# A change to a kernel

A Trainium2 kernel in raw Bass for eight cores. Each change is traced through the code before it is run; then its result is given, and at the end why.

## The inputs

From the reference program:

~~~python
D_MODEL = 1024
BATCH = 16
SEQ = 256
DEPTH = 1
DEC_BATCH = 2
DEC_SEQ = 1024
PAST_LEN = 512
GRID_W = 64
GLA_HEADS = 4
GLA_DK = 64
GLA_DV = 128
GLA_QK = GLA_HEADS * GLA_DK
GLA_WIDTH = GLA_HEADS * GLA_DV
GLA_GATE_RANK = 16
GLA_GATE_TEMP = 16.0
GLA_CHUNK = 64
DIFF_HEADS = 4
DIFF_DH = 64
DIFF_DV = 2 * DIFF_DH
DIFF_QK = DIFF_HEADS * 2 * DIFF_DH
DIFF_WIDTH = DIFF_HEADS * DIFF_DV
MIX_WIDTH = GLA_WIDTH + DIFF_WIDTH
ROPE_PAIRS = DIFF_DH // 4
ROPE_BASE = 10000.0
Q_BLOCK = 128
EPS = 1e-6
PROJ_SIZES = (GLA_QK, GLA_QK, GLA_WIDTH, GLA_GATE_RANK, GLA_GATE_RANK, DIFF_QK, DIFF_QK, DIFF_WIDTH, MIX_WIDTH)
PROJ_WIDTH = 3616
def setup_inputs(seed: int = 0) -> dict:
    key = jax.random.key(seed)
    ks = jax.random.split(key, 19)
    def nrm(k, shape, s):
        return s * jax.random.normal(k, shape, jnp.float32)
    return {
        'x_prompt': nrm(ks[0], (BATCH, SEQ, D_MODEL), 1.0),
        'x_sample': nrm(ks[1], (DEC_BATCH, DEC_SEQ, D_MODEL), 1.0),
        'cache_diff_k': nrm(ks[2], (DEC_BATCH, DEPTH, PAST_LEN, DIFF_HEADS, 2, DIFF_DH), 1.0),
        'cache_diff_v': nrm(ks[3], (DEC_BATCH, DEPTH, PAST_LEN, DIFF_HEADS, DIFF_DV), 1.0),
        'state_gla_fwd': nrm(ks[4], (DEC_BATCH, DEPTH, GLA_HEADS, GLA_DK, GLA_DV), 1.0),
        'state_gla_bwd': nrm(ks[5], (DEC_BATCH, DEPTH, GLA_HEADS, GLA_DK, GLA_DV), 1.0),
        'c': nrm(ks[6], (DEC_BATCH, D_MODEL), 1.0),
        'c_ctx': nrm(ks[7], (D_MODEL,), 1.0),
        'norm_gain': 1.0 + nrm(ks[8], (DEPTH, D_MODEL), 0.02),
        'w_mod': nrm(ks[9], (DEPTH, D_MODEL, 3 * D_MODEL), D_MODEL ** -0.5),
        'b_mod': nrm(ks[10], (DEPTH, 3 * D_MODEL), 0.02),
        'w_in': nrm(ks[11], (DEPTH, D_MODEL, PROJ_WIDTH), D_MODEL ** -0.5),
        'w_gla_alpha': nrm(ks[12], (DEPTH, 2, GLA_GATE_RANK, GLA_QK), GLA_GATE_RANK ** -0.5),
        'b_gla_alpha': 1.0 + nrm(ks[13], (DEPTH, 2, GLA_QK), 0.5),
        'diff_lambda': nrm(ks[14], (DEPTH, 4, DIFF_DH), 0.1),
        'gla_head_gain': 1.0 + nrm(ks[15], (DEPTH, GLA_DV), 0.02),
        'diff_head_gain': 1.0 + nrm(ks[16], (DEPTH, DIFF_DV), 0.02),
        'w_out': nrm(ks[17], (DEPTH, MIX_WIDTH, D_MODEL), MIX_WIDTH ** -0.5),
        'final_gain': 1.0 + nrm(ks[18], (D_MODEL,), 0.02),
    }
~~~

## The kernel

This version passes the check below. Parts that the changes do not touch are left out, as marked.

~~~python
import math
from contextlib import ExitStack
import numpy as np
import concourse.bass as bass
import concourse.mybir as mybir
from concourse.bass_utils import run_bass_kernel_spmd
F32 = mybir.dt.float32
BF16 = mybir.dt.bfloat16
AF = mybir.ActivationFunctionType
ALU = mybir.AluOpType
AX = mybir.AxisListType
N_CORES = 8
D = 1024
EPS = 1e-6
NTOK = 1536
NTILE = 12
PROJ = 3616
LAM_INIT = 0.2
SCALE_GLA = 0.125
SCALE_ATT = 0.125
C_LF01, C_LB01, C_LF16, C_LB16, C_MSF16, C_MSB16, C_ID, C_R, C_ONES, C_ONES16 = [i * 128 for i in range(10)]
C_TM = 10 * 128
NCONST = 10 * 128 + 4
M_DIR, M_DIR16, M_LR, M_SAME = 0, 6, 12, 16
NMASK = 16 + 3 * 128
SAME = {(0, 1): 0, (0, 2): 1, (1, 2): 2}
ARENA_BYTES = 207 * 1024
class Region:
    def __init__(self, arena, base, end):
        self.arena, self.base, self.cur, self.end = arena, base, base, end
    def take(self, shape, dt):
        per = 4 if dt == F32 else 2
        for s in shape[1:]:
            per *= s
        start = self.cur
        self.cur = start + (per + 31) // 32 * 32
        if self.cur > self.end:
            raise RuntimeError("region too small by %d" % (self.cur - self.end))
        v = self.arena[:, start:start + per].bitcast(dt)
        if len(shape) > 2:
            names = " ".join("d%d" % n for n in range(1, len(shape)))
            v = v.rearrange("p (%s) -> p %s" % (names, names), **{"d%d" % n: shape[n] for n in range(1, len(shape) - 1)})
        return v[0:shape[0]] if shape[0] < 128 else v
class Eng:
    def __init__(self, e, own):
        self.e, self.own, self.n, self.passed = e, own, 0, {}
    def wait_ge(self, sem, value):
        if value > self.passed.get(sem.name, 0):
            self.e.wait_ge(sem, value)
            self.passed[sem.name] = value
    def step(self, ins):
        ins.then_inc(self.own, 1)
        self.n += 1
        return self.n
def spread(main, side, lead=0):
    o, done = [], 0
    for n, it in enumerate(main):
        o += it
        if n >= lead:
            want = len(side) * (n - lead + 1) // (len(main) - lead)
            for s in side[done:want]:
                o += s
            done = want
    return o
def attention_steps():
    jobs = [(ci, h, p) for ci in range(3) for h in range(4) for p in range(1 if ci < 2 else 6)]
    steps = [[("qk",) + jobs[0], ("qk",) + jobs[1]]]
    for n, job in enumerate(jobs):
        st = [("qk",) + jobs[n + 2]] if n + 2 < len(jobs) else []
        st.append(("av",) + job)
        if job[2] == (0 if job[0] < 2 else 5):
            st.append(("ap",) + job[:2])
        steps.append(st)
    return steps
def work_order():
# ... lines 76 to 78 left out
    main = [("gq", 0, 0), ("gq", 1, 0)] + [("ab", T) for T in range(4)] + [("gq", 0, 1), ("gq", 1, 1)]
# ... lines 80 to 82 left out
    for n, it in enumerate(main):
        if it[0] == "ab":
            if it[1] < 6:
                late.setdefault(n + 2, []).append(("tr", it[1]))
            if it[1] % 2:
                late.setdefault(n + 2, []).append(("lr", it[1] // 2))
        if it == ("gv", 1):
            late.setdefault(n, []).append(("sq", 2))
        if it == ("gv", 3):
            late.setdefault(n, []).extend([("st", 2), ("rs", 2), ("xn", 2)])
        if it == ("gv", 5):
            late.setdefault(n, []).append(("h", 2))
        o += [it] + late.get(n, [])
    main, pend = [], []
    for h in range(4):
        main.append([("dq", h), ("rx", "q", h, 1)] + pend)
        pend = [("rr", "q", h, 1)]
    for h in range(4):
        main.append([("dk", h), ] + pend + [("rx", "k", h, 0), ("rx", "k", h, 1)])
        pend = []
        main.append([("dp", h), ("rr", "k", h, 0), ("rr", "k", h, 1)] + ([("tk", h - 1)] if h else []))
    main.append([("tk", 3)])
    side = [[("gz", u)] for u in (6, 7, 8, 0, 1)] + [[("gw", 8)], [("gz", 2)], [("gw", 7)], [("gz", 3)], [("gw", 6)], [("od",)],
            [("gz", 4)], [("gw", 0)], [("gz", 5)], [("gw", 1)], [("gw", 2)], [("gw", 3)], [("gw", 4)], [("gw", 5)]]
    o += spread(main, side)
    main = [[("G", 0, T)] for T in range(6)] + [[("dv", T)] for T in (8, 0, 9, 1, 10, 2, 11, 3, 4, 5, 6, 7)]
    main += [[("G", 1, T)] for T in range(6)]
    def post(T, half):
        return [[("hs", T, half)], [("hs", T + 1, half)], [("hp", T, half)], [("hp", T + 1, half)], [("ot", T, half)], [("ot", T + 1, half)]]
    steps = attention_steps()
    side = [[it] for it in (("gc", 0), ("gd", 0), ("gc", 1), ("oA",), ("ga", 0), ("gA", 0), ("gc", 2), ("ga", 1), ("gc", 3), ("gd", 1), ("go", 0),
                            ("ga", 2), ("gA", 1), ("hs", 0, 0), ("gc", 4), ("hs", 1, 0), ("ga", 3), ("hp", 0, 0), ("gc", 5), ("gd", 2), ("hp", 1, 0),
                            ("go", 1), ("gA", 2), ("ot", 0, 0), ("ga", 4), ("hs", 2, 0))]
    side += [steps[0], [("ot", 1, 0)], [("hs", 3, 0)], [("ga", 5)], [("hp", 2, 0)], steps[1], [("hp", 3, 0)], [("go", 2)], steps[2],
             [("ot", 2, 0)], [("hs", 4, 0)], steps[3], [("ot", 3, 0)], [("hs", 5, 0)], steps[4], [("hp", 4, 0)], steps[5], [("hp", 5, 0)], steps[6],
             [("ot", 4, 0)], steps[7], [("ot", 5, 0)], steps[8]]
    o += spread(main, side, 1)
    o += [("mr", 4), ("mr", 5)] + [("gb", i, nb) for i in range(2) for nb in range(2)]
    ends = post(0, 1) + [[("op", 0)], [("op", 1)], [("fs", 0)], [("fs", 1)], [("fn", 0)], [("fn", 1)]]
    ends += post(2, 1) + [[("op", 2)], [("op", 3)], [("fs", 2)], [("fs", 3)], [("fn", 2)], [("fn", 3)]]
    rest = steps[9:]
    for h in range(3):
        n = 6 * h + 6
        rest[n] = rest[n] + [("hs", "s", h)]
        rest[n + 1] = rest[n + 1] + [("hp", "s", h)]
        rest[n + 3] = rest[n + 3] + [("ot", "s", h)]
    o += spread(rest, ends)
    o += [("op", 4), ("op", 5), ("hs", "s", 3), ("hp", "s", 3), ("ot", "s", 3)]
    o += [("oq", 4), ("oq", 5), ("fs", 4), ("fs", 5), ("fn", 4), ("fn", 5)]
    return o
def evacuator(it):
    k = it[0]
    if k in ("rs", "gz", "gw", "gc", "gd", "od", "gb", "ot", "qk", "dv"):
        return "A"
    if k in ("ab", "gv", "gq", "tr", "tk", "dp"):
        return "A" if it[1] % 2 else "D"
    return "D"
NBANKS = {"st": 1, "mr": 1, "md": 1, "gq": 1, "ab": 1, "tr": 1, "lr": 1, "gv": 1, "dq": 2, "rr": 1, "gb": 1, "dk": 2, "dp": 1, "tk": 1,
          "dv": 1, "G": 1, "gz": 1, "gw": 1, "gc": 1, "gd": 1, "od": 1, "gA": 2, "oA": 2, "ga": 2, "go": 2, "ot": 1, "qk": 2, "av": 2, "op": 2}
def build_program():
    nc = bass.Bass("TRN2", target_bir_lowering=False)
    def din(name, shape):
        return nc.dram_tensor(name, list(shape), F32, kind="ExternalInput").ap()
    def dout(name, shape):
        return nc.dram_tensor(name, list(shape), F32, kind="ExternalOutput").ap()
    xT_d = din("xT", [8, 128, NTOK])
    xtm_d = din("xtm", [768, D])
    cvT_d = din("cvT", [128, 8, 2])
    gainT_d = din("gainT", [128, 8])
    wmod_d = din("wmod", [D, 3 * D])
# ... lines 153 to 175 left out
    with es:
        sems = {}
        def sem(name):
            if name not in sems:
                sems[name] = es.enter_context(nc.semaphore(name))
            return sems[name]
        P, A, V, G_, S_ = [Eng(e, sem("own_" + n)) for n, e in
                           (("pe", nc.tensor), ("act", nc.scalar), ("dve", nc.vector), ("pool", nc.gpsimd), ("sp", nc.sync))]
        ORDER = work_order()
        WHERE = {it: n for n, it in enumerate(ORDER)}
        NTH = {}
        BANKS, BEFORE, EV = {}, {}, {}
# ... lines 188 to 204 left out
        def free_banks(it):
            sets = [(b,) for b in range(8)] if NBANKS[it[0]] == 1 else [(b, b + 1) for b in (0, 2, 4, 6)]
            age = {c: max(last_read(held[b]) if b in held else -1 for b in c) for c in sets}
            c = min(sets, key=lambda c_: age[c_])
            if age[c] >= WHERE[it]:
                raise RuntimeError("no bank for %s" % (it,))
            return list(c)
        for it in ORDER:
# ... lines 213 to 228 left out
        for it in ORDER:
# ... lines 230 to 242 left out
        MM = {it: (sem("mm_" + it[0]), NTH[it]) for it in ORDER if it[0] in NBANKS}
        psum = nc.alloc_psum_tensor("psb", [128, 8, 512], F32)
        banks = [psum[:, i, :] for i in range(8)]
        def psb(it, i=0):
            return banks[BANKS[it][i]]
        def psb2(it):
            return psum[:, BANKS[it][0]:BANKS[it][0] + 2, :]
        arena = nc.alloc_sbuf_tensor("arena", [128, ARENA_BYTES], mybir.dt.uint8)
# ... lines 251 to 269 left out
        rr = [z0.take([128, 4], F32) for _ in range(2)]
# ... lines 271 to 276 left out
        def zone(n):
            r = Region(arena, z0.cur, z0.cur + n)
            z0.cur += n
            if z0.cur > ARENA_BYTES:
                raise RuntimeError("arena too small by %d" % (z0.cur - ARENA_BYTES))
            return r
        def again(z, skip=0):
            return Region(arena, z.base + skip, z.end)
        z1 = zone(4 * 1536 + 4 * 3072 + 12 * 1056)
        dqT = [z1.take([128, 768], BF16) for _ in range(4)]
        dkT = z1.take([128, 4, NTOK], BF16)
# ... lines 288 to 317 left out
        E = [t.take([128, 2, 512], BF16) for _ in range(4)]
# ... lines 319 to 329 left out
        lr_tm = [z6.take([128, 32], BF16) for _ in range(NTILE)]
        t = again(z6)
        attm = [t.take([128, 4, 256], BF16) for _ in range(3)]
        ktil = [t.take([128, 2, 2, 128], BF16) for _ in range(2)]
        sxb = [t.take([128, 4, 128], BF16) for _ in range(3)]
        t = again(z6)
        oT1 = t.take([128, 6, 4, 128], BF16)
        junk3 = t.take([128, D], F32)
        z7 = zone(26 * 1024)
        xu1 = z7.take([128, 8, 512], F32)
        t = again(z7)
        rcos = t.take([128, 1024], F32)
        rsin = t.take([128, 1024], F32)
        rx = [t.take([128, 512], BF16) for _ in range(4)]
        rt1 = [t.take([128, 512], F32) for _ in range(2)]
        rt2 = [t.take([128, 512], F32) for _ in range(2)]
        dkb = [t.take([128, 512], BF16) for _ in range(2)]
        ostage = [t.take([128, 512], F32) for _ in range(2)]
        t = again(z7)
        EB = [t.take([128, 2, 256], F32) for _ in range(2)]
        EBn = [t.take([128, 2, 256], F32) for _ in range(2)]
        qtil = [t.take([128, 2, 2, 128], BF16) for _ in range(6)]
        sx = [t.take([128, 4, 128], F32) for _ in range(3)]
        s_inb = t.take([128, 4, 128], BF16)
        t = again(z7)
        od = [t.take([128, 2, 4, 128], F32) for _ in range(2)] + [od2]
        fgain = t.take([128, D], F32)
        z8 = zone(26 * 1024)
        sqb = [z8.take([128, 8, 512], BF16) for _ in range(2)]
        t = again(z8)
        e_tm = [t.take([128, 512], F32) for _ in range(2)]
        ew = [t.take([128, 512], F32) for _ in range(2)]
        l_tm = [t.take([128, 512], BF16) for _ in range(9)]
        khat = [t.take([128, 512], BF16) for _ in range(9)]
        t = again(z8)
        s_in = t.take([128, 4, 128], F32)
        oT0 = [t.take([128, 4, 128], BF16) for _ in range(6)]
        t = again(z8, 14 * 1024)
        s0 = t.take([128, 4, 128], F32)
        t = again(z8, 8 * 1024)
        gt_bc = [t.take([128, D], F32) for _ in range(2)]
        mrow_g = t.take([2, D], F32)
        bmod_g = t.take([2, D], F32)
        xu = [xu0, xu1, xu0]
        OWN = [(0, 512), (512, 256)]
        SAMPLE = [(512, 512), (1024, 512)]
        xT_v = xT_d.rearrange("k p t -> p k t")
        WJOBS = [("win", 512), ("win", 1056), ("win", 1568), ("win", 2592), ("win", 2080), ("win", 3104), ("mod", 4), ("mod", 5)]
        WAT = {j: i for i, j in enumerate(WJOBS)}
        def wslot(job):
            i = WAT[job]
            return wbuf[i % 3], sem("d_w%d" % (i % 3)), 16 * (i // 3 + 1)
        def last(kind, *start):
            return [it for it in ORDER if it[:1 + len(start)] == (kind,) + start][-1]
        WLAST = [last("gv"), last("dq"), last("dp"), last("G", 0), last("dv"), last("G", 1), last("mr"), last("mr")]
        WLAST[2] = max(last("dp"), last("dk"), key=lambda it: WHERE[it])
        JOBS = [it for it in ORDER if it[0] == "qk"]
        RX = [it for it in ORDER if it[0] == "rx"]
        POSTS = [it[1:] for it in ORDER if it[0] == "hs"]
        OPS = [it for it in ORDER if it[0] == "op" and it[1] < 4 or it[0] == "oq"]
        ONO = {it[1]: i + 1 for i, it in enumerate(OPS)}
        PNO = {p: i for i, p in enumerate(POSTS)}
        STORES = [it for it in ORDER if it[0] in ("dp", "dv") and it[1] < 4]
        SNO = {it: i for i, it in enumerate(STORES)}
        FIRST, FIRST_MID, SECOND, SECOND_MID = range(4)
        def gla_buffers_free(e):
            e.wait_ge(sem("ropeadd"), 12)
            e.wait_ge(*MM[last("rr")])
            e.wait_ge(*MM[last("tk")])
        def first_weights_done(e):
            e.wait_ge(*MM[last("ab")])
            e.wait_ge(*MM[last("tr")])
            e.wait_ge(*MM[last("lr")])
        def sums_done(e):
            for k_ in ("gw", "gc", "gd", "od", "oA", "gA"):
                e.wait_ge(*MM[last(k_)])
        def kblock(ci, h, kb):
            if ci < 2:
                T = 2 * ci + kb
            elif kb < 4:
                return ckT[h][:, kb * 128:(kb + 1) * 128], cv1[kb][:, h, 0:129]
            else:
                T = kb
            return dkT[:, h, T * 128:(T + 1) * 128], dv1[T][:, h, 0:129]
        def pe():
            def mm(out, lhsT, rhs, start, stop):
                return nc.tensor.matmul(out, lhsT=lhsT, rhs=rhs, start=start, stop=stop)
            def h_ready(blk):
                P.wait_ge(sem("hA"), 3 * (blk + 1))
                P.wait_ge(sem("hD"), 5 * (blk + 1))
            def fm(it, wb, c0, ranges):
                for kc in range(8):
                    for ri, (t0, nt) in enumerate(ranges):
                        h_ready((t0 + nt - 1) // 512)
                        ins = mm(psb(it, ri)[:, 0:nt], wb[:, kc, c0:c0 + 128], hT[t0 // 512][:, kc, t0 % 512:t0 % 512 + nt],
                                 kc == 0, kc == 7)
                ins.then_inc(MM[it][0], 1)
            def tm(it, wb, c0, n, T):
                h_ready(T // 4)
                for kc in range(8):
                    ins = mm(psb(it)[:, 0:n], hT[T // 4][:, kc, (T % 4) * 128:(T % 4 + 1) * 128], wb[:, kc, c0:c0 + n],
                             kc == 0, kc == 7)
                ins.then_inc(MM[it][0], 1)
            ident = constb[:, C_ID:C_ID + 128]
            for it in ORDER:
# ... lines 435 to 453 left out
                elif k == "md":
# ... lines 455 to 461 left out
                    ins.then_inc(MM[it][0], 1)
                elif k == "gq":
                    P.wait_ge(sem("d_wAB"), 32)
                    fm(it, wAB, it[1] * 128, OWN[it[2]:it[2] + 1])
                elif k == "ab":
                    P.wait_ge(sem("d_wAB"), 32)
                    tm(it, wAB, 256, 288, it[1])
                elif k == "tr":
                    P.wait_ge(*EV[("ab", it[1])])
                    for j in range(2):
                        ins = mm(psb(it)[:, j * 128:(j + 1) * 128], gkb[it[1] % 3][:, j * 128:(j + 1) * 128], ident, True, True)
                    ins.then_inc(MM[it][0], 1)
                elif k == "lr":
                    q = it[1]
                    for i in range(2):
                        P.wait_ge(*EV[("ab", 2 * q + i)])
                        ins = mm(psb(it)[0:32, i * 128:(i + 1) * 128], lr_tm[2 * q + i], ident, True, True)
                    ins.then_inc(MM[it][0], 1)
                elif k in ("gv", "dp", "dv", "G"):
                    c0 = {"gv": 512, "dp": 1568, "dv": 2080}.get(k) or 2592 + it[1] * 512
                    wb, s, v = wslot(("win", c0))
                    P.wait_ge(s, v)
                    tm(it, wb, 0, 512, it[-1])
                elif k in ("dq", "dk"):
                    wb, s, v = wslot(("win", 1056 if k == "dq" else 1568))
                    P.wait_ge(s, v)
                    fm(it, wb, it[1] * 128, OWN if k == "dq" else SAMPLE)
                elif k == "rr":
                    _, kind, h, ri = it
                    n = NTH[("rx",) + it[1:]]
                    nt = 256 if kind == "q" else 512
                    P.wait_ge(sem("rxA"), n)
                    mm(psb(it)[:, 0:nt], constb[:, C_R:C_R + 128], rx[(n - 1) % 4][:, 0:nt], True, True).then_inc(MM[it][0], 1)
                elif k == "gb":
                    _, i, nb = it
                    P.wait_ge(sem("selr"), 1)
                    P.wait_ge(*EV[("mr", 5)])
                    mm(psb(it), selr[:, i, :], mrow_g[0:2, nb * 512:(nb + 1) * 512], True, True).then_inc(MM[it][0], 1)
                elif k == "tk":
                    P.wait_ge(*EV[("dp", it[1])])
                    for h in range(4):
                        ins = mm(psb(it)[:, h * 128:(h + 1) * 128], dkb[it[1] % 2][:, h * 128:(h + 1) * 128], ident, True, True)
                    ins.then_inc(MM[it][0], 1)
                elif k == "gz":
                    u = it[1]
                    P.wait_ge(sem("d_wal"), 32)
                    if u < 6:
                        P.wait_ge(*EV[("lr", u // 2)])
                        P.wait_ge(sem("lrT"), 1)
                        ins = mm(psb(it), lrT[:, u * 128:(u + 1) * 128], wal, True, True)
                    else:
                        P.wait_ge(*EV[("lr", u - 3)])
                        P.wait_ge(sem("lrTo"), 3)
                        for i in range(2):
                            t0 = (u - 6) * 256 + i * 128
                            ins = mm(psb(it)[:, i * 256:(i + 1) * 256], lrTo[:, t0:t0 + 128], walo, True, True)
                    ins.then_inc(MM[it][0], 1)
                elif k == "gw":
# ... lines 520 to 536 left out
                elif k == "gc":
                    T = it[1]
# ... lines 539 to 566 left out
                elif k == "gA":
                    p_ = it[1]
                    for i in range(2):
                        P.wait_ge(sem("khat"), NTH[("gw", 2 * p_ + i)])
                        P.wait_ge(*EV[("gv", 2 * p_ + i)])
                    for second in range(2 if p_ < 2 else 1):
                        for d in range(2):
                            T = 2 * p_ + (d ^ second)
# ... lines 575 to 579 left out
                elif k == "oA":
                    for T in range(6, NTILE):
                        P.wait_ge(*EV[("gv", T)])
                    for g_ in range(3):
                        P.wait_ge(sem("khat"), NTH[("gw", 6 + g_)])
# ... lines 585 to 591 left out
                elif k == "ga":
                    T = it[1]
# ... lines 594 to 601 left out
                elif k == "go":
                    p_ = it[1]
                    P.wait_ge(sem("sxb"), p_ + 1)
                    for i in range(2):
                        T = 2 * p_ + i
                        P.wait_ge(*EV[("ga", T)])
                        for j in range(2):
                            for hp in range(2):
                                h = 2 * j + hp
                                ob = psb(it, hp)[:, (i * 2 + j) * 128:(i * 2 + j + 1) * 128]
                                for d in range(2):
                                    mm(ob, attm[T % 3][:, hp * 2 + j, d * 128:(d + 1) * 128], gv_tm[T][:, h * 128:(h + 1) * 128], d == 0, False)
                                ds = [d for d in range(2) if p_ == 2 or d != i]
                                for d in ds:
                                    sb_ = sxb[p_] if d != i else s_inb
                                    ins = mm(ob, qtil[T][hp * 64:(hp + 1) * 64, d, j, :], sb_[hp * 64:(hp + 1) * 64, d * 2 + j, :], False, d == ds[-1])
                    ins.then_inc(MM[it][0], 1)
                elif k == "ot":
                    n = PNO[it[1:]]
                    P.wait_ge(sem("ogb"), n + 1)
                    for h in range(2 if it[1] == "s" else 4):
                        ins = mm(psb(it)[:, h * 128:(h + 1) * 128], ogb[n % 2][:, h * 128:(h + 1) * 128], ident, True, True)
                    ins.then_inc(MM[it][0], 1)
                elif k == "qk":
                    _, ci, h, p = it
                    if ci < 2:
                        P.wait_ge(*EV[("tk", 2 * ci)])
                        P.wait_ge(*EV[("tk", 2 * ci + 1)])
                        P.wait_ge(sem("dqp"), 4)
                    else:
                        P.wait_ge(sem("ropeadd"), 12)
                        P.wait_ge(sem("d_ck"), 64)
                    for i in range(2):
                        kap, _ = kblock(ci, h, 2 * p + i)
                        for m in range(2):
                            ins = mm(psb(it, m)[:, i * 256:(i + 1) * 256], kap[m * 64:(m + 1) * 64, :],
                                     dqT[h][m * 64:(m + 1) * 64, ci * 256:ci * 256 + 256], True, True)
                    ins.then_inc(MM[it][0], 1)
                elif k == "av":
                    _, ci, h, p = it
                    nkb = 2 if ci < 2 else 12
                    job = ("qk",) + it[1:]
                    P.wait_ge(*EV[job])
                    P.wait_ge(sem("dv1s"), NTILE)
                    if ci == 2:
                        P.wait_ge(sem("d_cv"), 64)
                        P.wait_ge(sem("cvs"), 4)
                    es_ = E[(NTH[job] - 1) % 4]
                    for i in range(2):
                        kb = 2 * p + i
                        _, vap = kblock(ci, h, kb)
                        if ci < 2 or kb >= 4:
                            P.wait_ge(*EV[("dv", 2 * ci + kb if ci < 2 else kb)])
                        for qb in range(2):
                            for m in range(2):
# ... lines 657 to 659 left out
                elif k == "op":
                    T = it[1]
# ... lines 662 to 673 left out
                elif k == "oq":
                    T = it[1]
                    P.wait_ge(*EV[("ot", "s", 3)])
                    for nb in range(2):
                        mm(psb(("op", T), nb), oT1[:, T, 3, :], woutb[:, 7, nb * 512:(nb + 1) * 512], False, True).then_inc(sem("op_done"), 1)
        def act():
            a = nc.scalar
            A.wait_ge(sem("d_small"), 64)
            a.activation(out=cs, in_=cvT, func=AF.Silu).then_inc(sem("cs"), 1)
            for it in ORDER:
# ... lines 684 to 687 left out
                if k == "sq":
                    b = it[1]
                    if b >= 2:
                        A.wait_ge(*MM[("st", b - 2)])
                    for hf in range(2):
                        A.wait_ge(sem("d_x%d%d" % (b, hf)), 16)
                        a.activation(out=sqb[b % 2][:, hf * 4:(hf + 1) * 4, :], in_=xu[b][:, hf * 4:(hf + 1) * 4, :],
                                     func=AF.Square).then_inc(sem("sq"), 1)
                elif k == "rs":
                    b = it[1]
                    A.wait_ge(*MM[("st", b)])
                    A.wait_ge(sem("epsb"), 1)
                    a.activation(out=rs1[b % 2], in_=psb(("st", b)), func=AF.Ln, bias=epsb, scale=1.0 / D).then_inc(EV[it][0], 1)
                    A.wait_ge(*EV[it])
                    if b >= 2:
                        A.wait_ge(sem("xn"), 2 * (b - 1))
                    a.activation(out=rstd[b % 2], in_=rs1[b % 2], func=AF.Exp, scale=-0.5).then_inc(sem("rstd"), 1)
                elif k == "h":
# ... lines 706 to 709 left out
                    for kc in (0, 3, 6):
                        a.activation(out=hT[b][:, kc, :], in_=xu[b][:, kc, :], func=AF.Identity, bias=modT[:, 0, kc, ii:ii + 1],
                                     scale=aT[:, kc, ii:ii + 1]).then_inc(sem("hA"), 1)
                    if b == 2:
                        A.wait_ge(sem("lam2"), 2)
# ... lines 715 to 719 left out
                elif k == "ab" and mine:
                    T = it[1]
# ... lines 722 to 724 left out
                    if T < 6:
                        if T >= 3:
                            A.wait_ge(*MM[("tr", T - 3)])
                        ins = a.copy(out=gkb[T % 3], in_=ps[:, 0:256])
                    ins.then_inc(EV[it][0], 1)
                elif k == "tr" and mine:
                    T = it[1]
                    a.copy(out=gkT[:, :, T * 128:(T + 1) * 128], in_=psb(it)[:, 0:256].rearrange("p (j t) -> p j t", j=2)).then_inc(EV[it][0], 1)
                elif k == "gv" and mine:
                    a.copy(out=gv_tm[it[1]], in_=psb(it)).then_inc(EV[it][0], 1)
                elif k == "rx":
                    _, kind, h, ri = it
# ... lines 737 to 739 left out
                    A.wait_ge(*MM[src])
                    A.wait_ge(sem("hD"), 10)
                    if n > 4:
                        A.wait_ge(*MM[("rr",) + RX[n - 5][1:]])
                    a.copy(out=rx[(n - 1) % 4][:, 0:nt], in_=psb(src, ri)[:, 0:nt]).then_inc(sem("rxA"), 1)
                elif k == "gb":
                    _, i, nb = it
                    sums_done(A)
                    a.copy(out=gt_bc[i][:, nb * 512:(nb + 1) * 512], in_=psb(it)).then_inc(EV[it][0], 1)
                elif k in ("dp", "dv") and mine:
                    T = it[1]
                    ps = psb(it)
                    if k == "dp":
                        if T >= 2:
                            A.wait_ge(*MM[("tk", T - 2)])
                        ins = a.copy(out=dkb[T % 2], in_=ps)
                    else:
                        ins = a.copy(out=dv1[T][:, :, 0:128], in_=ps.rearrange("p (h v) -> p h v", h=4))
                    if T < 4:
                        n = SNO[it]
                        if n >= 2:
                            A.wait_ge(sem("d_os%d" % (n % 2)), 16 * (n // 2))
                        ins = a.copy(out=ostage[n % 2], in_=ps)
                    ins.then_inc(EV[it][0], 1)
                elif k == "tk" and mine:
                    T = it[1]
                    A.wait_ge(sem("hD"), 15)
                    a.copy(out=dkT[:, :, T * 128:(T + 1) * 128], in_=psb(it).rearrange("p (h t) -> p h t", h=4)).then_inc(EV[it][0], 1)
                elif k == "G":
                    _, nb, T = it
                    A.wait_ge(*MM[it])
                    a.activation(out=Gt[:, T, nb * 512:(nb + 1) * 512], in_=psb(it), func=AF.Tanh, scale=0.5).then_inc(sem("tanh"), 1)
                elif k == "gz":
                    u = it[1]
                    n = NTH[it]
                    if n > 2:
                        A.wait_ge(sem("l"), n - 2)
                    a.activation(out=e_tm[n % 2], in_=psb(it), func=AF.Exp, scale=-1.0).then_inc(EV[it][0], 1)
                    A.wait_ge(*EV[it])
                    a.activation(out=l_tm[u], in_=e_tm[n % 2], func=AF.Ln, bias=1.0, scale=1.0).then_inc(sem("l"), 1)
# ... lines 780 to 815 left out
                elif k == "ot":
                    _, T, half = it
                    pv = psb(it).rearrange("p (h t) -> p h t", h=4)
                    if T == "s":
                        a.copy(out=oT1[:, 4:6, half, :], in_=pv[:, 0:2, :]).then_inc(EV[it][0], 1)
                    elif half == 0:
                        A.wait_ge(sem("khat"), 9)
                        a.copy(out=oT0[T], in_=pv).then_inc(EV[it][0], 1)
                    else:
                        A.wait_ge(*MM[("go", 2)])
                        a.copy(out=oT1[:, T], in_=pv).then_inc(EV[it][0], 1)
                elif k == "qk":
                    n = NTH[it] - 1
# ... lines 829 to 833 left out
                elif k == "fs":
                    T = it[1]
# ... lines 836 to 842 left out
        def dve():
            v = nc.vector
            v.memset(epsb, EPS).then_inc(sem("epsb"), 1)
            for it in ORDER:
# ... lines 847 to 863 left out
                elif k == "mt":
                    V.wait_ge(*MM[("md", 3)])
                    V.wait_ge(sem("d_small"), 64)
                    v.tensor_tensor(out=modT.rearrange("p a b c -> p (a b) c"), in0=psb(("md", 0))[:, 0:32].rearrange("p (a c) -> p a c", c=2),
# ... lines 868 to 873 left out
                elif k == "h":
# ... lines 875 to 877 left out
                    for kc in (1, 2, 4, 5, 7):
                        v.tensor_scalar(out=hT[b][:, kc, :], in0=xu[b][:, kc, :], scalar1=aT[:, kc, ii:ii + 1], scalar2=modT[:, 0, kc, ii:ii + 1],
                                        op0=ALU.mult, op1=ALU.add).then_inc(sem("hD"), 1)
                    if b == 1:
                        v.memset(lrT, 1.0).then_inc(sem("lrT"), 1)
# ... lines 883 to 915 left out
                elif k == "ab" and mine:
                    T = it[1]
# ... lines 918 to 920 left out
                    if T < 6:
                        if T >= 3:
                            V.wait_ge(*MM[("tr", T - 3)])
                        ins = v.tensor_copy(out=gkb[T % 3], in_=ps[:, 0:256])
                    ins.then_inc(EV[it][0], 1)
                elif k == "tr" and mine:
                    T = it[1]
# ... lines 928 to 940 left out
                elif k == "dq":
                    h = it[1]
                    V.wait_ge(*MM[it])
                    V.wait_ge(sem("hA"), 9)
                    v.tensor_copy(out=dqT[h][:, 0:512], in_=psb(it, 0)).then_inc(sem("dqp"), 1)
                elif k == "rx":
# ... lines 947 to 952 left out
                    if n > 2:
                        V.wait_ge(sem("ropeadd"), n - 2)
                    v.tensor_tensor(out=rt1[(n - 1) % 2][:, 0:nt], in0=psb(("d" + kind, h), ri)[:, 0:nt], in1=rcos[:, c0:c0 + nt],
                                    op=ALU.mult).then_inc(EV[it][0], 1)
                elif k == "rr":
                    _, kind, h, ri = it
                    n = NTH[("rx",) + it[1:]]
                    nt = 256 if kind == "q" else 512
                    c0 = 512 * ri if kind == "k" else 0
                    if n > 2:
                        V.wait_ge(sem("ropeadd"), n - 2)
                    v.tensor_tensor(out=rt2[(n - 1) % 2][:, 0:nt], in0=psb(it)[:, 0:nt], in1=rsin[:, c0:c0 + nt], op=ALU.mult).then_inc(EV[it][0], 1)
                elif k == "dp" and mine:
                    T = it[1]
                    ps = psb(it)
                    if T >= 2:
                        V.wait_ge(*MM[("tk", T - 2)])
                    v.tensor_copy(out=dkb[T % 2], in_=ps)
                    n = SNO[it]
                    if n >= 2:
                        V.wait_ge(sem("d_os%d" % (n % 2)), 16 * (n // 2))
                    v.tensor_copy(out=ostage[n % 2], in_=ps).then_inc(EV[it][0], 1)
                elif k == "tk" and mine:
                    T = it[1]
                    V.wait_ge(sem("hA"), 9)
                    v.tensor_copy(out=dkT[:, :, T * 128:(T + 1) * 128], in_=psb(it).rearrange("p (h t) -> p h t", h=4)).then_inc(EV[it][0], 1)
                elif k == "G":
                    _, nb, T = it
                    V.wait_ge(sem("tanh"), NTH[it])
                    g_ = Gt[:, T, nb * 512:(nb + 1) * 512]
                    v.scalar_tensor_tensor(out=g_, in0=g_, scalar=1.0, in1=psb(it), op0=ALU.add, op1=ALU.mult).then_inc(EV[it][0], 1)
                elif k == "gw":
                    u = it[1]
                    V.wait_ge(*EV[it])
                    kv = gk_tm[:, u:u + 1, :].to_broadcast([128, 2, 256]) if u < 6 else gk_tm[:, 2 * u - 6:2 * u - 4, :]
                    for T in ((u,) if u < 6 else (2 * u - 6, 2 * u - 5)):
                        V.wait_ge(*EV[("ab", T)])
                    n = NTH[it]
                    v.tensor_tensor(out=khat[u].rearrange("p (a b) -> p a b", a=2), in0=kv,
                                    in1=ew[n % 2].rearrange("p (a b) -> p a b", a=2), op=ALU.mult).then_inc(sem("khat"), 1)
                elif k == "gc":
                    T = it[1]
                    V.wait_ge(*EV[it])
                    for j in range(2):
                        for ri in range(2):
                            V.wait_ge(*EV[("gq", j, ri)])
                    v.tensor_tensor(out=qtil[T], in0=gqT[:, :, T * 128:(T + 1) * 128].unsqueeze(1).to_broadcast([128, 2, 2, 128]),
                                    in1=EB[NTH[it] % 2].rearrange("p d (j t) -> p d j t", j=2), op=ALU.mult).then_inc(sem("qt"), 1)
                elif k == "ga":
                    T = it[1]
# ... lines 1003 to 1029 left out
                    def by(kind):
                        return dd[p_][:, kind, :].unsqueeze(2).to_broadcast([128, 4, 128])
# ... lines 1032 to 1079 left out
                        V.wait_ge(sem("G"), 12)
# ... lines 1081 to 1083 left out
                        V.wait_ge(sem("G"), NTH[("G", half, T)])
# ... lines 1085 to 1104 left out
                elif k == "oq" or k == "op" and it[1] < 4:
                    T = it[1]
                    n = ONO[T]
                    ii = 0 if T < 4 else 1
                    V.wait_ge(*MM[last("G")])
                    if n > 2:
                        V.wait_ge(sem("d_y%d" % (T % 2)), 16 * ((n - 1) // 2))
                    V.wait_ge(*EV[("gb", 1, 1)])
                    for nb in range(2):
                        V.wait_ge(sem("op_done"), 2 * (n - 1) + nb + 1)
# ... lines 1115 to 1120 left out
                elif k == "fn":
                    T = it[1]
# ... lines 1123 to 1125 left out
        def pool():
            p = nc.gpsimd
            def load_weights(i):
                job = WJOBS[i]
                buf, s, _ = wslot(job)
                if i >= 3:
                    G_.wait_ge(*MM[WLAST[i - 3]])
                c0 = job[1] if job[0] == "win" else job[1] * 512
                src = win_d if job[0] == "win" else wmod_d
                p.dma_start(out=buf, in_=src[:, c0:c0 + 512].rearrange("(k p) n -> p k n", p=128)).then_inc(s, 16)
            p.dma_start(out=constb, in_=const_d).then_inc(sem("d_const"), 16)
            p.dma_start(out=maskb, in_=mask_d).then_inc(sem("d_const"), 16)
# ... lines 1138 to 1148 left out
            for it in ORDER:
                k = it[0]
                if k == "rr":
# ... lines 1152 to 1156 left out
                    G_.wait_ge(*EV[("rx",) + it[1:]])
                    G_.wait_ge(sem("hA"), 9)
                    dst = dqT[h][:, 512:768] if kind == "q" else dkT[:, h, 512 + c0:1024 + c0]
                    p.tensor_tensor(out=dst, in0=rt1[(n - 1) % 2][:, 0:nt], in1=rt2[(n - 1) % 2][:, 0:nt], op=ALU.add).then_inc(sem("ropeadd"), 1)
                elif k == "gc":
                    T = it[1]
# ... lines 1163 to 1168 left out
                    if n > 2:
                        G_.wait_ge(*MM[("ga", T - 2)])
                    G_.wait_ge(*EV[("tr", 4)])
                    G_.wait_ge(*EV[("tr", 5)])
                    p.tensor_tensor(out=ktil[T % 2], in0=gkT[:, :, T * 128:(T + 1) * 128].unsqueeze(1).to_broadcast([128, 2, 2, 128]),
                                    in1=EBn[n % 2].rearrange("p d (j t) -> p d j t", j=2), op=ALU.mult).then_inc(sem("kt"), 1)
# ... lines 1175 to 1179 left out
                    p.tensor_tensor(out=g_, in0=g_, in1=hg[:, nb:nb + 1, :].to_broadcast([128, 4, 128]), op=ALU.mult).then_inc(sem("G"), 1)
# ... lines 1181 to 1190 left out
                elif k == "fs":
                    T = it[1]
# ... lines 1193 to 1213 left out
        def sp():
# ... lines 1215 to 1225 left out
            q.dma_start(out=dlam, in_=dlam_d.partition_broadcast(128)).then_inc(sem("d_dlam"), 16)
            S_.wait_ge(sem("hA"), 3)
            S_.wait_ge(sem("hD"), 5)
            for hf in range(2):
                q.dma_start(out=xu[2][:, hf * 4:(hf + 1) * 4, :], in_=xT_v[:, hf * 4:(hf + 1) * 4, 2 * 512:3 * 512]).then_inc(sem("d_x2%d" % hf), 16)
            S_.wait_ge(sem("hA"), 6)
            S_.wait_ge(sem("hD"), 10)
            q.dma_start(out=rcos, in_=cos_d).then_inc(sem("d_rope"), 16)
            q.dma_start(out=rsin, in_=sin_d).then_inc(sem("d_rope"), 16)
            for it in ORDER:
                k = it[0]
                if it in SNO:
                    T = it[1]
# ... lines 1239 to 1259 left out
                elif k == "op" and it[1] < 4:
                    T = it[1]
                    S_.wait_ge(sem("yadd"), ONO[T])
                    q.dma_start(out=xt[T % 2], in_=xtm_d[(T + 2) * 128:(T + 3) * 128, :]).then_inc(sem("d_xt%d" % (T % 2)), 16)
                elif k == "fn":
                    T = it[1]
# ... lines 1266 to 1279 left out
def _consts():
# ... lines 1281 to 1291 left out
    R = np.zeros((128, 128), np.float32)
# ... lines 1293 to 1318 left out
def make_in_maps(x_prompt, x_sample, cache_diff_k, cache_diff_v, state_gla_fwd, state_gla_bwd, c, c_ctx,
# ... lines 1320 to 1337 left out
    for j in range(N_CORES):
# ... lines 1339 to 1342 left out
        X = np.concatenate([x_prompt[2 * j], x_prompt[2 * j + 1], x_sample[b][tok]], axis=0)
# ... lines 1344 to 1355 left out
        m.update({
# ... lines 1357 to 1359 left out
            "ckT": f(np.transpose(f(cache_diff_k)[b, 0].reshape(512, 4, 128), (1, 2, 0))),
            "cv": f(f(cache_diff_v)[b, 0].reshape(512, 512)),
            "s0": f(np.stack([f(state_gla_fwd)[b, 0].reshape(2, 128, 128), f(state_gla_bwd)[b, 0].reshape(2, 128, 128)], axis=0).transpose(2, 0, 1, 3).reshape(128, 512)),
            "mask": mask, "ropecos": cos, "ropesin": sin,
        })
        maps.append(m)
    return maps
def assemble(results):
    y_prompt = np.zeros((16, 256, D), np.float32)
    y_sample = np.zeros((2, 1024, D), np.float32)
    ndk = np.zeros((16, 1, 256, 4, 2, 64), np.float32)
    ndv = np.zeros((16, 1, 256, 4, 128), np.float32)
    nsf = np.zeros((16, 1, 4, 64, 128), np.float32)
    nsb = np.zeros((16, 1, 4, 64, 128), np.float32)
    for j, res in enumerate(results):
        b, r = j // 4, j % 4
        y_prompt[2 * j:2 * j + 2] = np.asarray(res["yp"]).reshape(2, 256, D)
        y_sample[b, r * 256:(r + 1) * 256] = np.asarray(res["ys"])
        ndk[2 * j:2 * j + 2, 0] = np.asarray(res["ndk"]).reshape(2, 256, 4, 2, 64)
        ndv[2 * j:2 * j + 2, 0] = np.asarray(res["ndv"]).reshape(2, 256, 4, 128)
        ns = np.asarray(res["ns"]).reshape(2, 128, 2, 2, 128).transpose(2, 0, 3, 1, 4)
        nsf[2 * j:2 * j + 2, 0] = ns[0].reshape(2, 4, 64, 128)
        nsb[2 * j:2 * j + 2, 0] = ns[1].reshape(2, 4, 64, 128)
    return (y_prompt, y_sample, ndk, ndv, nsf, nsb)
_NC_CACHE = {}
def kernel(**inputs):
    maps = make_in_maps(**inputs)
    if "nc" not in _NC_CACHE:
        _NC_CACHE["nc"] = build_program()
    nc = _NC_CACHE["nc"]
    res = run_bass_kernel_spmd(nc, maps, core_ids=list(range(N_CORES)))
    return assemble(res.results)
~~~

## The check

Each version is built for the chip and then run in the instruction-level simulator with its race detector on. The run must end, and the outputs must be finite and agree with the reference within bounds. A version can fail by a data race, a semaphore race, a deadlock, NaN or inf, wrong values, a read of memory that it has not written, or a refusal by the build. The simulator fills memory that was never written with NaN and refuses most reads of bytes that still belong to an earlier tile.

## Change 1, to the kernel above

~~~diff
--- before.py
+++ after.py
@@ -100,8 +100,7 @@
     for h in range(4):
         main.append([("dk", h), ] + pend + [("rx", "k", h, 0), ("rx", "k", h, 1)])
         pend = []
-        main.append([("dp", h), ("rr", "k", h, 0), ("rr", "k", h, 1)] + ([("tk", h - 1)] if h else []))
-    main.append([("tk", 3)])
+        main.append([("dp", h), ("rr", "k", h, 0), ("rr", "k", h, 1)])
     side = [[("gz", u)] for u in (6, 7, 8, 0, 1)] + [[("gw", 8)], [("gz", 2)], [("gw", 7)], [("gz", 3)], [("gw", 6)], [("od",)],
             [("gz", 4)], [("gw", 0)], [("gz", 5)], [("gw", 1)], [("gw", 2)], [("gw", 3)], [("gw", 4)], [("gw", 5)]]
     o += spread(main, side)
@@ -134,10 +133,10 @@
     k = it[0]
     if k in ("rs", "gz", "gw", "gc", "gd", "od", "gb", "ot", "qk", "dv"):
         return "A"
-    if k in ("ab", "gv", "gq", "tr", "tk", "dp"):
+    if k in ("ab", "gv", "gq", "tr", "dp"):
         return "A" if it[1] % 2 else "D"
     return "D"
-NBANKS = {"st": 1, "mr": 1, "md": 1, "gq": 1, "ab": 1, "tr": 1, "lr": 1, "gv": 1, "dq": 2, "rr": 1, "gb": 1, "dk": 2, "dp": 1, "tk": 1,
+NBANKS = {"st": 1, "mr": 1, "md": 1, "gq": 1, "ab": 1, "tr": 1, "lr": 1, "gv": 1, "dq": 2, "rr": 1, "gb": 1, "dk": 2, "dp": 1,
           "dv": 1, "G": 1, "gz": 1, "gw": 1, "gc": 1, "gd": 1, "od": 1, "gA": 2, "oA": 2, "ga": 2, "go": 2, "ot": 1, "qk": 2, "av": 2, "op": 2}
 def build_program():
     nc = bass.Bass("TRN2", target_bir_lowering=False)
@@ -343,7 +342,7 @@
         rx = [t.take([128, 512], BF16) for _ in range(4)]
         rt1 = [t.take([128, 512], F32) for _ in range(2)]
         rt2 = [t.take([128, 512], F32) for _ in range(2)]
-        dkb = [t.take([128, 512], BF16) for _ in range(2)]
+        t = again(z7, 22 * 1024)
         ostage = [t.take([128, 512], F32) for _ in range(2)]
         t = again(z7)
         EB = [t.take([128, 2, 256], F32) for _ in range(2)]
@@ -373,6 +372,7 @@
         xu = [xu0, xu1, xu0]
         OWN = [(0, 512), (512, 256)]
         SAMPLE = [(512, 512), (1024, 512)]
+        PROMPTS = [(0, 512)]
         xT_v = xT_d.rearrange("k p t -> p k t")
         WJOBS = [("win", 512), ("win", 1056), ("win", 1568), ("win", 2592), ("win", 2080), ("win", 3104), ("mod", 4), ("mod", 5)]
         WAT = {j: i for i, j in enumerate(WJOBS)}
@@ -395,7 +395,6 @@
         def gla_buffers_free(e):
             e.wait_ge(sem("ropeadd"), 12)
             e.wait_ge(*MM[last("rr")])
-            e.wait_ge(*MM[last("tk")])
         def first_weights_done(e):
             e.wait_ge(*MM[last("ab")])
             e.wait_ge(*MM[last("tr")])
@@ -477,15 +476,15 @@
                         P.wait_ge(*EV[("ab", 2 * q + i)])
                         ins = mm(psb(it)[0:32, i * 128:(i + 1) * 128], lr_tm[2 * q + i], ident, True, True)
                     ins.then_inc(MM[it][0], 1)
-                elif k in ("gv", "dp", "dv", "G"):
-                    c0 = {"gv": 512, "dp": 1568, "dv": 2080}.get(k) or 2592 + it[1] * 512
+                elif k in ("gv", "dv", "G"):
+                    c0 = {"gv": 512, "dv": 2080}.get(k) or 2592 + it[1] * 512
                     wb, s, v = wslot(("win", c0))
                     P.wait_ge(s, v)
                     tm(it, wb, 0, 512, it[-1])
-                elif k in ("dq", "dk"):
+                elif k in ("dq", "dk", "dp"):
                     wb, s, v = wslot(("win", 1056 if k == "dq" else 1568))
                     P.wait_ge(s, v)
-                    fm(it, wb, it[1] * 128, OWN if k == "dq" else SAMPLE)
+                    fm(it, wb, it[1] * 128, {"dq": OWN, "dk": SAMPLE, "dp": PROMPTS}[k])
                 elif k == "rr":
                     _, kind, h, ri = it
                     n = NTH[("rx",) + it[1:]]
@@ -497,11 +496,6 @@
                     P.wait_ge(sem("selr"), 1)
                     P.wait_ge(*EV[("mr", 5)])
                     mm(psb(it), selr[:, i, :], mrow_g[0:2, nb * 512:(nb + 1) * 512], True, True).then_inc(MM[it][0], 1)
-                elif k == "tk":
-                    P.wait_ge(*EV[("dp", it[1])])
-                    for h in range(4):
-                        ins = mm(psb(it)[:, h * 128:(h + 1) * 128], dkb[it[1] % 2][:, h * 128:(h + 1) * 128], ident, True, True)
-                    ins.then_inc(MM[it][0], 1)
                 elif k == "gz":
                     u = it[1]
                     P.wait_ge(sem("d_wal"), 32)
@@ -625,8 +619,7 @@
                 elif k == "qk":
                     _, ci, h, p = it
                     if ci < 2:
-                        P.wait_ge(*EV[("tk", 2 * ci)])
-                        P.wait_ge(*EV[("tk", 2 * ci + 1)])
+                        P.wait_ge(*EV[("dp", h)])
                         P.wait_ge(sem("dqp"), 4)
                     else:
                         P.wait_ge(sem("ropeadd"), 12)
@@ -750,9 +743,8 @@
                     T = it[1]
                     ps = psb(it)
                     if k == "dp":
-                        if T >= 2:
-                            A.wait_ge(*MM[("tk", T - 2)])
-                        ins = a.copy(out=dkb[T % 2], in_=ps)
+                        A.wait_ge(sem("hD"), 15)
+                        ins = a.copy(out=dkT[:, T, 0:512], in_=ps)
                     else:
                         ins = a.copy(out=dv1[T][:, :, 0:128], in_=ps.rearrange("p (h v) -> p h v", h=4))
                     if T < 4:
@@ -761,10 +753,6 @@
                             A.wait_ge(sem("d_os%d" % (n % 2)), 16 * (n // 2))
                         ins = a.copy(out=ostage[n % 2], in_=ps)
                     ins.then_inc(EV[it][0], 1)
-                elif k == "tk" and mine:
-                    T = it[1]
-                    A.wait_ge(sem("hD"), 15)
-                    a.copy(out=dkT[:, :, T * 128:(T + 1) * 128], in_=psb(it).rearrange("p (h t) -> p h t", h=4)).then_inc(EV[it][0], 1)
                 elif k == "G":
                     _, nb, T = it
                     A.wait_ge(*MM[it])
@@ -965,17 +953,12 @@
                 elif k == "dp" and mine:
                     T = it[1]
                     ps = psb(it)
-                    if T >= 2:
-                        V.wait_ge(*MM[("tk", T - 2)])
-                    v.tensor_copy(out=dkb[T % 2], in_=ps)
+                    V.wait_ge(sem("hA"), 9)
+                    v.tensor_copy(out=dkT[:, T, 0:512], in_=ps)
                     n = SNO[it]
                     if n >= 2:
                         V.wait_ge(sem("d_os%d" % (n % 2)), 16 * (n // 2))
                     v.tensor_copy(out=ostage[n % 2], in_=ps).then_inc(EV[it][0], 1)
-                elif k == "tk" and mine:
-                    T = it[1]
-                    V.wait_ge(sem("hA"), 9)
-                    v.tensor_copy(out=dkT[:, :, T * 128:(T + 1) * 128], in_=psb(it).rearrange("p (h t) -> p h t", h=4)).then_inc(EV[it][0], 1)
                 elif k == "G":
                     _, nb, T = it
                     V.wait_ge(sem("tanh"), NTH[it])
@@ -1375,7 +1358,7 @@
         b, r = j // 4, j % 4
         y_prompt[2 * j:2 * j + 2] = np.asarray(res["yp"]).reshape(2, 256, D)
         y_sample[b, r * 256:(r + 1) * 256] = np.asarray(res["ys"])
-        ndk[2 * j:2 * j + 2, 0] = np.asarray(res["ndk"]).reshape(2, 256, 4, 2, 64)
+        ndk[2 * j:2 * j + 2, 0] = np.asarray(res["ndk"]).reshape(4, 128, 512).transpose(2, 0, 1).reshape(2, 256, 4, 2, 64)
         ndv[2 * j:2 * j + 2, 0] = np.asarray(res["ndv"]).reshape(2, 256, 4, 128)
         ns = np.asarray(res["ns"]).reshape(2, 128, 2, 2, 128).transpose(2, 0, 3, 1, 4)
         nsf[2 * j:2 * j + 2, 0] = ns[0].reshape(2, 4, 64, 128)
~~~

### Trace

1. Hunks in order.
- `work_order`: every `("tk", …)` item leaves `main`, which goes from 13 to 12 groups for `spread`.
- `evacuator`, `NBANKS`: "tk" is dropped; "dp" keeps one bank.
- z7 layout: the two `dkb` tiles go, and `ostage` is taken from `again(z7, 22 * 1024)`.
- `PROMPTS = [(0, 512)]` is new.
- `gla_buffers_free`: the `last("tk")` wait goes.
- PE: "dp" moves from `tm` to `fm`; the "tk" branch goes; "qk" waits on `EV[("dp", h)]`.
- ACT and DVE: "dp" writes `dkT[:, T, 0:512]` and waits on `hD` 15 or `hA` 9; the "tk" branches go.
- `assemble`: `ndk` is reshaped and transposed.

2. Partly left out and not guessed at: the start of `work_order`, the construction of `EV`, `BANKS` and `BEFORE`, the lines before each engine's branch, the SP store body, and the buffers sharing z1.

3. Order. The groups become four of dq, then dk h and dp h alternately. `side` has 5 + 14 = 19 entries. In `spread`, trip 0 emits 19*1//12 = 1, trip 5 reaches 9, and trip 11 reaches 19, so nothing is lost. Could the shift put a consumer before its producer? `side` keeps its own order: gz 6, 7, 8, 0, 1, then gw 8, and so on. Their printed inputs (`lr`, `ab`) belong to the earlier part of the order, to which this block is appended. Main keeps dk h, its rx, dp h, its rr. No backward edge is introduced.

4. Banks. Could `free_banks` raise "no bank" in the new order? The dk pair is read by ACT and DVE at the two rx items of the same group, before any further allocation. The dp, rr and gz banks are read at their own items. `NBANKS["dp"]` is 1, and `fm` with one range calls only `psb(it, 0)`. Its output is 512 fp32 = 2048 bytes, exactly one bank, which agrees with the Trainium skill's PSUM page. No bank outlives its slot.

5. The new matmul, h = 0. `fm(it, wb, 0, PROMPTS)` runs kc 0 to 7 with `h_ready(511 // 512 = 0)`, so `hA` ≥ 3 and `hD` ≥ 5, covering all eight kc slices of `hT[0]`. The lhsT is `wb[:, kc, 0:128]`, the rhs is `hT[0][:, kc, 0:512]`, and the flags start at kc 0 and stop at kc 7. For h = 3 the columns are 384:512 of the 512-wide slot. The result is features of head h by prompt tokens, the same orientation as dk, which already used this routine. `wslot(("win", 1568))` is slot 2, value 16, unchanged. The slot is reloaded only after `WLAST[2]`, the later of last dp and last dk, so the reload waits for ("dp", 3).

6. The write to `dkT`. The tile is [128, 4, 1536] bf16. Four dp items write `dkT[:, 0..3, 0:512]`. The removed tk wrote `dkT[:, :, T*128:(T+1)*128]` for T 0 to 3: the same bytes, sliced by token instead of by head. Pool's adds write `dkT[:, h, 512 + c0:1024 + c0]`, from 512 up, so they are disjoint. Operands are legal: ACT and DVE read one fp32 PSUM tensor and write bf16 SBUF.

7. Is an earlier occupant of these z1 bytes still being read? The removed ACT tk waited for `hD` 15 and the DVE tk for `hA` 9; the new dp branches carry exactly these waits. DVE's five `hD` increments per block over three blocks give 15; ACT's three give 9. Each engine's own h reads are covered by its wait for the dp matmul: before that matmul the PE had passed `h_ready(2)`, so `hA` 9 and `hD` 15, in the `tm` items of T 8 to 11. The PE's earlier reads precede the dp matmul whose completion the evacuator needs. The occupants themselves are left out, and the printed waits cover the last h block of both engines.

8. Does the wait on `hD` 15 create a cycle? ACT waits for DVE's h 2, attached to ("gv", 5), before the appended dq/dk/dp block. DVE's `hA` 9 likewise refers to earlier work. Both point backward, as does qk's wait on dp.

9. The reader. For ci < 2, `kblock` gives `dkT[:, h, T * 128:(T + 1) * 128]` with T 0 to 3, within head h only. The job needs dp h alone, and the wait is `EV[("dp", h)]`. Does that increment cover the `dkT` copy? On DVE it rides on the second `tensor_copy`, into `ostage`; on ACT, `ins` is overwritten so the `ostage` copy carries it. The Trainium skill states ScalarE and VectorE queues are strict FIFO, and that on DVE the next operation does not start until the pipe empties, while warning that this drain is no visibility fence for a following read. The reader here is PE, waiting for the completion of an entire later 512-column operation on the writer's engine. For DVE, the skill reports that one intervening operation removes the stale read; for ScalarE the skill gives no such measurement, and FIFO order carries the argument. This is the least firmly stated edge, though no unsignalled final write remains.

10. The ci = 2 jobs read T 4 to 11 of `dkT` under `ropeadd` 12: 4 q plus 8 k adds = 12. They need nothing from dp.

11. z7 in bytes: rcos 4096, rsin 4096, rx 4 × 1024, rt1 2 × 2048, rt2 2 × 2048 = 20480. `dkb` held 20480 to 22528. `ostage` now begins at 22528, where it began before, and ends at 22528 + 4096 = 26624, exactly the zone's end. No refusal arises: `take` raises only on `self.cur > self.end`.

12. The removed wait in `gla_buffers_free`. Later tiles are EB 4096, EBn 4096, qtil 6144, sx 6144, s_inb 1024, total 21504. Only s_inb (20480 to 21504) lay on `dkb`, and nothing occupies those bytes in the rope layout now. rcos, rsin, rt1 and rt2 are finished at `ropeadd` 12; rx is finished at the last rr matmul. Both waits stay. `ostage` lies above 21504 and above xu1's 16384, so its lifetime meets none of these.

13. Stores. `STORES` still holds dp 0 to 3 and dv 0 to 3. Slots alternate n % 2, and the third store waits `d_os0` ≥ 16 as before. Each dp now stages head h as features by tokens.

14. Host. With block h stored as rows h*128 onward, `reshape(4, 128, 512)` is (head, feature, token); `transpose(2, 0, 1)` gives (512, 4, 128), and the final reshape splits 512 into 2 prompts of 256 and 128 into 2 × 64. This matches the feature order of `w_in`. The store slice is left out, but its 128 × 512 staging shape is unchanged and the transpose fits a row block per index.

15. Leftover names: no printed line still looks up `("tk", …)` in `EV`, `MM` or `last`, and `dkb` has no printed user.

16. Weighing: no fault follows from the printed lines. The riskiest new access is the direct write of `dkT[:, T, 0:512]` from dp; it is closed before by `hD` 15 / `hA` 9 and after by `P.wait_ge(*EV[("dp", h)])`. The remaining doubt is in left-out z1 overlays and the store slice. The version is expected to pass.

Verdict before the run: it passes the check (chance of passing: 91 in 100).

### Result

The version passed the check. It also gave the right result on a Trainium2 chip.

## Why change 1 passed

A near version failed with a data race:

~~~text
RaceCondition: Single-core race (core 0)
WRITE(arena) without proper synchronization with prior op READ(arena) that updates d_os0 to 64, but this WRITE only waited on d_os0 >= 32. The prior op is SDMA packets on HWDGE queue of SP (qSPDynamicHW) engines 0,1,2,3,4,5,6,7,8,9,10,11,12,13,14,15 (#23 on engine 0).
Prior Instruction I-3275 :  SP DMACopy out=[dt.float32@ndv_set+131072:[[512, 128], [1, 512]]] in=[dt.float32@arena_set+44656:[[52992, 128], [1, 512]]] queue=qSPDynamicHW mode=Copy oob_is_err=True cce_op=AluOpType.bypass single_packet=False ant_dge_precooked=True  update:S[d_os0]+=16
[cut]
~~~

From that version to this one:

~~~diff
--- before.py
+++ after.py
@@ -343,4 +343,5 @@
         rt1 = [t.take([128, 512], F32) for _ in range(2)]
         rt2 = [t.take([128, 512], F32) for _ in range(2)]
+        t = again(z7, 22 * 1024)
         ostage = [t.take([128, 512], F32) for _ in range(2)]
         t = again(z7)
~~~

The easiest place to break was z7, where the two `dkb` tiles had kept `ostage` out of the bytes that the GLA tiles later take. The line that keeps it right is `t = again(z7, 22 * 1024)`: `ostage` stays at 22528 to 26624, and EB, EBn, qtil, sx and `s_inb` end at 21504.

Without that line `ostage` moves to 20480 to 24576, and slot 0 (20480 to 22528) covers `s_inb` (20480 to 21504). The near version's message names the SP store I-3275, which reads `arena` and raises `d_os0` to 64. It is the fourth store from slot 0 (n = 6, the `dv` of T = 2; 131072 elements are 256 rows of 512). A WRITE to `arena` had waited only for `d_os0 >= 32`. The printed part does not show that write, but every tile of z7 is printed, and `s_inb` is the only later one on those bytes. Nothing in `gla_buffers_free` waits for `d_os0`.

The rule comes from the code, and the message shows it enforced: tiles overlaid in one zone need their writes ordered after every earlier reader, DMA included (here by a wait), or disjoint bytes. In the kernel before the change `dkb` occupied 20480 to 22528, and the wait on `last("tk")` released it.

The trace in hindsight. The forecast was right, and step 12 decided it: it sums the later tiles to 21504, sets `ostage` above them, and explains why the removed tk wait is not needed. Step 11's 20480, 22528 and 26624 recount. Step 16 ranks the `dkT` write as riskiest, while the near run broke at `ostage`. Step 4 is false in one detail: for h = 0, `pend` puts `("rr", "q", 3, 1)`, which takes a bank, between `("dk", 0)` and its rx items, so the pair is not read before any further allocation. This does no harm, because `free_banks` takes the set that was read longest ago and raises if that set is still to be read. Steps 2, 7 and 14 leaned on unprinted z1 neighbours and store lines; the pass settles, for the check, the z1 doubt of step 7, the store slice of step 14 and the completion edge of step 9. The correct chip run agrees with it.

To carry over. When a change deletes a tile from an overlaid zone, recompute the start of every tile taken after it, and check whether any slides under a later overlay whose writers do not wait for its DMA reads.
